# A change to a kernel

A Trainium2 kernel in raw Bass for eight cores. Each change is traced through the code before it is run; then its result is given, and at the end why.

## The inputs

From the reference program:

~~~python
D_MODEL = 2048
BATCH = 4
SEQ = 2048
DEPTH = 1
DEC_BATCH = 128
DEC_SEQ = 4
PAST_LEN = 8192
HEAD_DIM = 64
ATTN_WIDTH = D_MODEL // 2
N_HEADS = ATTN_WIDTH // HEAD_DIM
N_KV_HEADS = max(1, N_HEADS // 8)
GROUP = N_HEADS // N_KV_HEADS
WINDOW = 128
BLOCK = 128
GMLP_WIDTH = D_MODEL - ATTN_WIDTH
GMLP_HEADS = 8
GMLP_HEAD_DIM = GMLP_WIDTH // GMLP_HEADS
CHUNK = 128
D_FF = 4 * D_MODEL
NUM_BUCKETS = 32
MAX_DISTANCE = 128
EPS = 1e-6
Q_COLS = N_HEADS * HEAD_DIM
KV_COLS = N_KV_HEADS * HEAD_DIM
IN_COLS = Q_COLS + 2 * KV_COLS + 2 * GMLP_WIDTH
SPLITS = (Q_COLS, Q_COLS + KV_COLS, Q_COLS + 2 * KV_COLS, Q_COLS + 2 * KV_COLS + GMLP_WIDTH)
def setup_inputs(seed: int = 0) -> dict:
    key = jax.random.key(seed)
    ks = jax.random.split(key, 24)
    f32 = jnp.float32
    def nrm(k, shape, scale):
        return jax.random.normal(k, shape, f32) * scale
    cw = min(WINDOW, PAST_LEN)
    d_s = D_MODEL ** -0.5
    return {
        'x_prompt': nrm(ks[0], (BATCH, SEQ, D_MODEL), 1.0),
        'x_sample': nrm(ks[1], (DEC_BATCH, DEC_SEQ, D_MODEL), 1.0),
        'cache_k': nrm(ks[2], (DEPTH, DEC_BATCH, cw, N_KV_HEADS, HEAD_DIM), 1.0),
        'cache_v': nrm(ks[3], (DEPTH, DEC_BATCH, cw, N_KV_HEADS, HEAD_DIM), 1.0),
        'c_prompt': nrm(ks[4], (BATCH, D_MODEL), 1.0),
        'c_sample': nrm(ks[5], (DEC_BATCH, D_MODEL), 1.0),
        'rel_bias_table': nrm(ks[6], (NUM_BUCKETS, N_HEADS), 0.5),
        'w_ada': nrm(ks[7], (DEPTH, D_MODEL, 6 * D_MODEL), 0.5 * d_s),
        'b_ada': nrm(ks[8], (DEPTH, 6 * D_MODEL), 0.02),
        'g_pre_mix': 1.0 + nrm(ks[9], (DEPTH, D_MODEL), 0.05),
        'w_in': nrm(ks[10], (DEPTH, D_MODEL, IN_COLS), d_s),
        'attn_sinks': nrm(ks[11], (DEPTH, N_HEADS), 1.0),
        'gmlp_v_gain': 1.0 + nrm(ks[12], (DEPTH, GMLP_HEADS, GMLP_HEAD_DIM), 0.05),
        'gmlp_w_s': nrm(ks[13], (DEPTH, GMLP_HEADS, CHUNK, CHUNK), CHUNK ** -0.5),
        'gmlp_b_s': 1.0 + nrm(ks[14], (DEPTH, GMLP_HEADS, CHUNK), 0.05),
        'g_attn_out': 1.0 + nrm(ks[15], (DEPTH, ATTN_WIDTH), 0.05),
        'g_gmlp_out': 1.0 + nrm(ks[16], (DEPTH, GMLP_WIDTH), 0.05),
        'w_out': nrm(ks[17], (DEPTH, D_MODEL, D_MODEL), d_s),
        'g_post_mix': 1.0 + nrm(ks[18], (DEPTH, D_MODEL), 0.05),
        'g_pre_ff': 1.0 + nrm(ks[19], (DEPTH, D_MODEL), 0.05),
        'w_ff1': nrm(ks[20], (DEPTH, D_MODEL, D_FF), d_s),
        'w_ff2': nrm(ks[21], (DEPTH, D_FF, D_MODEL), D_FF ** -0.5),
        'g_post_ff': 1.0 + nrm(ks[22], (DEPTH, D_MODEL), 0.05),
    }
~~~

## The kernel

This version passes the check below. Parts that the changes do not touch are left out, as marked.

~~~python
import math
import numpy as np
import concourse.bass as bass
import concourse.mybir as mybir
from concourse.bass_utils import run_bass_kernel_spmd
F32 = mybir.dt.float32
BF16 = mybir.dt.bfloat16
AF = mybir.ActivationFunctionType
ALU = mybir.AluOpType
AX = mybir.AxisListType
NCORES = 8
D = 2048
TP, TS, TH = 1024, 64, 128
TM = TP + TS
TT = TM + TH
GROUPS = [(0, 512), (512, 512), (1024, 64)]
EPS = 1e-6
NEG = -30000.0
UNITW = 4096
SBUF_BASE = 16512
def build_program():
    nc = bass.Bass("TRN2", target_bir_lowering=False)
    def din(name, shape):
        return nc.dram_tensor(name, list(shape), F32, kind="ExternalInput").ap()
    def dout(name, shape):
        return nc.dram_tensor(name, list(shape), F32, kind="ExternalOutput").ap()
# ... lines 27 to 48 left out
    wff1_d = din("wff1_u", [32, 128, UNITW])
    wff2_d = din("wff2_u", [32, 128, UNITW])
    yT = dout("yT", [D, TM])
# ... lines 52 to 54 left out
    a_dr_t = nc.dram_tensor("a_scr", [16, 383], F32)
    a_dr = a_dr_t.ap()
    x1_dr = nc.dram_tensor("x1_scr", [D, TM], F32).ap()
    def sem(name):
        return nc.alloc_semaphore(name)
    def sb(name, off, shape, dt=F32):
        n = 1
        for s in shape:
            n *= s
        t = nc.alloc_sbuf_tensor_at(name, [128, n], dt, offset=SBUF_BASE + 4 * off).ap()
        if len(shape) == 2:
            t = t.rearrange("p (a b) -> p a b", a=shape[0])
        elif len(shape) == 3:
            t = t.rearrange("p (a b c) -> p a b c", a=shape[0], b=shape[1])
        return t
    ident_f = sb("ident_f", 0, [128])
    ident_b = sb("ident_b", 128, [128], BF16)
    ones_b = sb("ones_b", 192, [128], BF16)
# ... lines 73 to 80 left out
    cf = sb("cf", 2880, [16, 17])
# ... lines 82 to 85 left out
    ring = [sb("ring%d" % i, 3600 + 2048 * i, [UNITW], BF16) for i in range(4)]
    HT = sb("HT", 11792, [16, TT], BF16)
    RBC = sb("RBC", 21520, [TT])
    XT = sb("XT", 22736, [16, TT])
# ... lines 90 to 118 left out
    QT = sb("QT", 29736, [8, TM], BF16)
    KT = sb("KT", 34088, [TT], BF16)
    GUT = sb("GUT", 34696, [8, TM], BF16)
    KOUT = sb("KOUT", 39048, [192])
    GV = sb("GV", 39240, [9, 1024], BF16)
    V = sb("V", 43848, [10, 128], BF16)
# ... lines 125 to 127 left out
    GVOUT = sb("GVOUT", 44488, [1024])
    VOUT = sb("VOUT", 45512, [2, 128])
# ... lines 130 to 133 left out
    MT = sb("MT", 11792, [16, TM], BF16)
    RA = sb("RA", 21520, [TM])
# ... lines 136 to 138 left out
    SQA = [sb("SQA%d" % i, 49096 + 128 * i, [256], BF16) for i in range(2)]
    st2 = [sb("st2_%d" % i, 49352 + 16 * i, [16]) for i in range(3)]
    Vn = sb("Vn", 44488, [16, 128], BF16)
    QS = sb("QS", 45512, [16, 32], BF16)
    SS2 = [sb("SS2_%d" % i, 45768 + 528 * i, [4, 132]) for i in range(2)]
    Ps = [sb("Ps%d" % i, 46824 + 264 * i, [4, 132], BF16) for i in range(2)]
    PTS = sb("PTS", 47352, [4, 32], BF16)
    PTN = sb("PTN", 47416, [4, 32], BF16)
    sst = [sb("sst%d" % i, 47480 + 32 * i, [32]) for i in range(2)]
    SQS = sb("SQS", 47544, [512], BF16)
    GO = [sb("GO%d" % i, 44488 + 512 * i, [4, 128]) for i in range(2)]
    SQG = [sb("SQG%d" % i, 45512 + 256 * i, [4, 128], BF16) for i in range(3)]
    RG = sb("RG", 46288, [TM])
    OT = sb("OT", 22736, [16, TM])
# ... lines 153 to 163 left out
    H2T = sb("H2T", 11792, [16, TM], BF16)
    W2G = [sb("W2G%d" % i, o, [2, 2048], BF16) for i, o in enumerate((7696, 9744, 20496, 49872))]
    W2H = [sb("W2H%d" % i, 11792 + 2048 * i, [2, 2048], BF16) for i in range(4)]
    ACC = sb("ACC", 22736, [16, TM])
    HID = sb("HID", 40144, [16, TM], BF16)
    rl = [sb("rl%d" % i, 48848 + 512 * i, [512]) for i in range(2)]
    sqf = [sb("sqf%d" % i, 40144 + 544 * i, [TM], BF16) for i in range(2)]
    RB4 = sb("RB4", 41232, [TM])
    yo = [sb("yo%d" % i, 42320 + 1088 * i, [TM]) for i in range(3)]
    xf = [sb("xf%d" % i, 45584 + 1088 * i, [TM]) for i in range(3)]
    ftm = [sb("ftm%d" % i, 48848 + 1088 * i, [TM]) for i in range(2)]
    fts = sb("fts", 51024, [64])
    ps = [nc.alloc_psum_tensor("ps%d" % i, [128, 512], F32).ap() for i in range(8)]
    ada_order = [u for i in range(8) for u in (i, 8 + i)] + list(range(16, 48))
    U_WI, U_ADA2, U_WO, U_W1 = 16, 30, 62, 70
    def slot_of(U):
        return U % 4 if U < U_W1 else (U - U_W1) % 2
    def loads_of(U):
        return U // 4 + 1 if U < U_W1 else 18 + (U - U_W1) // 2 + 1
# ... lines 183 to 185 left out
    ld_ring = [sem("ld_ring%d" % i) for i in range(4)]
# ... lines 187 to 198 left out
    st_k, st_v, st_gv, st_y = sem("st_k"), sem("st_v"), sem("st_gv"), sem("st_y")
# ... lines 200 to 209 left out
    wo_mm, wo_a, wo_b, wo_o, wo_sq, wo_ss, wo_rb = (sem("wo_mm"), sem("wo_a"), sem("wo_b"), sem("wo_o"), sem("wo_sq"),
                                                    sem("wo_ss"), sem("wo_rb"))
    rb2_a, rb3_v, rb3_a = sem("rb2_a"), sem("rb3_v"), sem("rb3_a")
    ld_xc, rs_d, x1_sq, x1_ss, st_x1 = [sem("ld_xc%d" % i) for i in range(3)], sem("rs_d"), sem("x1_sq"), sem("x1_ss"), sem("st_x1")
    md_x, md_s, md_d, md_a = sem("md_x"), sem("md_s"), sem("md_d"), sem("md_a")
    ld_w2 = [sem("ld_w2_%d" % i) for i in range(4)]
    f1_mm, f1_a, f1_v, f2_mm, f2_a, f2_v = sem("f1_mm"), sem("f1_a"), sem("f1_v"), sem("f2_mm"), sem("f2_a"), sem("f2_v")
    ff_sq, ff_ss, rb4_v, rb4_a = sem("ff_sq"), sem("ff_ss"), sem("rb4_v"), sem("rb4_a")
    ld_xf, fr_d = [sem("ld_xf%d" % i) for i in range(3)], sem("fr_d")
    st_yo = [sem("st_yo%d" % i) for i in range(3)]
    SSG = [(0, 512), (512, 512), (1024, 192)]
    FM = [("q", c) for c in range(8)] + [("k", 0)] + [("gu", h) for h in range(8)]
    FMG = [(ci, kind, idx, o, n) for ci, (kind, idx) in enumerate(FM)
           for (o, n) in GROUPS + ([(TM, TH)] if kind == "k" else [])]
    NFM = len(FMG)
    TILES = [(t_ * 128, 128) for t_ in range(8)] + [(TP, TS)]
    VTILES = TILES + [(TM, TH)]
    G_KOUT = [g for g, f in enumerate(FMG) if f[1] == "k" and f[3] in (512, 1024)]
    G_GV, G_V = NFM, NFM + 36
    NIN = G_V + 10
    G_VOUT = [G_V + 7, G_V + 8]
    ATT = [(qb, m) for qb in range(8) for m in range(4)]
    def seg(s):
        return modT[:, s * 16:(s + 1) * 16, :]
    def gbc(i):
        return gT[:, i * 16:(i + 1) * 16].unsqueeze(2).broadcast_to([128, 16, 17])
    def bt(ap):
        return ap.rearrange("p (b t) -> p b t", t=4)
    def pair(ap):
        return ap.rearrange("p (a b) -> p a b", a=2)
    def att_dv(idx):
        return 2 * idx + min(idx, 4)
    def sp(e):
# ... lines 243 to 247 left out
        for kc in range(16):
# ... lines 249 to 253 left out
        for b_ in range(16):
            e.dma_start(out=mrep[b_ * 4:(b_ + 1) * 4, :, :], in_=wsT_d[0:4, :, 0:4]).then_inc(ld_mrep, 16)
        e.dma_start(out=bsr[0:1], in_=bs_d.rearrange("o (h i) -> o h i", h=8)).then_inc(ld_bs, 16)
        e.dma_start(out=vgain, in_=vgain_d.partition_broadcast(128)).then_inc(ld_vg, 16)
# ... lines 258 to 285 left out
        for b_ in range(16):
            e.dma_start(out=Vn[0:4, b_, :], in_=V[b_ * 4:(b_ + 1) * 4, 8, :]).then_inc(ld_vn, 16)
        for kc in range(16):
            if kc == 0:
# ... lines 290 to 293 left out
        e.wait_ge(f2_mm, 384)
        for kc in range(16):
            if kc >= 3:
                e.wait_ge(fr_d, 4 * (kc - 3) + 4)
            if kc == 0:
                e.wait_ge(st_x1, 256)
            e.dma_start(out=xf[kc % 3], in_=x1_dr[kc * 128:(kc + 1) * 128, :]).then_inc(ld_xf[kc % 3], 16)
# ... lines 301 to 303 left out
        for i in range(3):
            e.wait_ge(st_yo[i], 16 * len(range(i, 16, 3)))
    def last_group(u):
        return max(g for g, f in enumerate(FMG) if f[0] // 2 == u)
    def pool(e):
        def ring_load(U, src):
            e.dma_start(out=ring[slot_of(U)], in_=src, max_dma_last_dim=4096).then_inc(ld_ring[slot_of(U)], 16)
        def ada_load(n):
            if n >= 48:
                return
            if 4 <= n < 16 or n >= 20:
                e.wait_ge(ada_mm, n - 3)
            elif n >= 16:
                e.wait_ge(in_mm, (G_GV + 18, G_GV + 27, G_V, NIN)[n - 16])
            ring_load(n if n < 16 else U_ADA2 + n - 16, wada_d[ada_order[n]])
        def wi_load(n):
            if n >= 14:
                return
            if n < 4:
                e.wait_ge(ada_mm, 13 + n)
            elif n < 13:
                e.wait_ge(in_mm, last_group(n - 4) + 1)
            else:
                e.wait_ge(in_mm, G_GV + 9)
            ring_load(U_WI + n, wfm_d[n] if n < 9 else wtm_d[n - 9])
        def wo_load(n):
            if n >= 8:
                return
            if n < 4:
                e.wait_ge(ada_mm, 45 + n)
            else:
                e.wait_ge(wo_mm, 12 * (n - 3))
            ring_load(U_WO + n, wout_d[n])
        def w1_load(u):
            if u < 2:
                e.wait_ge(wo_mm, 84 + 12 * u)
            else:
                e.wait_ge(f1_mm, 6 * (u - 1))
            ring_load(U_W1 + u, wff1_d[u])
        def w2_load(g):
            if g == 0:
                e.wait_ge(md_d, 16)
                e.wait_ge(md_a, 16)
            elif g < 7:
                e.wait_ge(f2_mm, 48 * g)
            else:
                e.wait_ge(f1_mm, 192)
            for uu in range(4):
                dst = W2G[uu] if g < 7 else W2H[uu]
                e.dma_start(out=dst.rearrange("p a b -> p (a b)"), in_=wff2_d[g * 4 + uu],
                            max_dma_last_dim=4096).then_inc(ld_w2[uu], 16)
# ... lines 355 to 361 left out
        e.wait_ge(mod_a, 16)
        e.dma_start(out=KcT.rearrange("p a b -> p (a b)"), in_=ckT_d, max_dma_last_dim=4096).then_inc(ld_kc, 16)
        e.dma_start(out=Vc.rearrange("p a b -> p (a b)"), in_=cv_d, max_dma_last_dim=4096).then_inc(ld_vc, 16)
        for n in range(3, 12):
            wi_load(n)
# ... lines 367 to 375 left out
        for t in range(35):
            idx = t - 2
            if 0 <= idx < 32:
# ... lines 379 to 382 left out
                e.wait_ge(att_x, idx + 1)
                e.tensor_tensor(stb[:, 12:16], stb[:, 4:8], stb[:, 8:12], ALU.add).then_inc(att_p, 1)
                e.wait_ge(att_p, 4 * idx + 2)
                e.tensor_tensor(stb[:, 12:16], stb[:, 12:16], mone, ALU.pow).then_inc(att_p, 1)
# ... lines 387 to 396 left out
        for it in range(48):
            m, (o, n) = it // 3, GROUPS[it % 3]
            if it % 6 == 0:
                wo_load(it // 6 + 3)
            e.wait_ge(wo_b, it + 1)
            e.tensor_tensor(OT[:, m, o:o + n], ta[it % 2][:, 0:n], tb[it % 2][:, 0:n], ALU.add).then_inc(wo_o, 1)
        for u in range(4):
            w1_load(u)
        nw1 = 4
        for g in range(8):
            w2_load(g)
            while nw1 < min(10 + 4 * g, 32):
                w1_load(nw1)
                nw1 += 1
    def dve(e):
        def ada_evict(n, bank):
            u = ada_order[n]
            e.wait_ge(ada_mm, n + 1)
            e.tensor_tensor(modT[:, 2 * u:2 * u + 2, :], pair(ps[bank][:, 0:34]),
                            badaT[:, 2 * u:2 * u + 2].unsqueeze(2).broadcast_to([128, 2, 17]), ALU.add).then_inc(ada_ev, 1)
            if n in (23, 39, 47):
                e.wait_ge(ada_ev, n + 1)
            if n == 23:
                e.tensor_tensor(cm, seg(2), gbc(1), ALU.mult).then_inc(cst2, 1)
            if n == 39:
                e.scalar_tensor_tensor(a2, seg(4), 1.0, gbc(2), ALU.add, ALU.mult).then_inc(cst2, 1)
            if n == 47:
                e.tensor_tensor(cf, seg(5), gbc(3), ALU.mult).then_inc(cst2, 1)
        e.wait_ge(ld_c, 80)
        e.tensor_copy(ident_b, ident_f).then_inc(cst_v, 1)
        e.memset(ones_b, 1.0).then_inc(cst_v, 1)
        e.wait_ge(ssx_mm, 16)
        for gi, (o, n) in enumerate(SSG):
# ... lines 430 to 600 left out
        def rg_scale(ti):
            o, n = TILES[ti]
            e.wait_ge(gm_ss, 2 * ti + 2)
            e.tensor_scalar(RG[:, o:o + n], ps[6][:, 0:n], 1.0 / 1024, EPS, ALU.mult, ALU.add).then_inc(gm_rg, 1)
        for ti, (o, n) in enumerate(TILES):
# ... lines 606 to 624 left out
        for it in range(48):
# ... lines 626 to 633 left out
        for gi, (o, n) in enumerate(GROUPS):
# ... lines 635 to 637 left out
        for kc in range(16):
# ... lines 639 to 652 left out
        for gi, (o, n) in enumerate(GROUPS):
# ... lines 654 to 656 left out
        for kc in range(16):
# ... lines 658 to 668 left out
            e.tensor_tensor(bt(H2T[:, kc, TP:TM]), bt(tmpsb),
                            modT[:, 48 + kc, 1:17].unsqueeze(2).broadcast_to([128, 16, 4]), ALU.add).then_inc(md_d, 1)
        def ffn1_square(g):
            for G in range(24 * g, 24 * g + 24):
                hs, (o, n) = (G // 3) % 16, GROUPS[G % 3]
                e.wait_ge(f1_a, G + 1)
                if g >= 2:
                    e.wait_ge(f2_mm, 48 * (g - 1))
                e.tensor_tensor(HID[:, hs, o:o + n], rl[G % 2][:, 0:n], rl[G % 2][:, 0:n], ALU.mult).then_inc(f1_v, 1)
        ffn1_square(0)
        for g in range(8):
            if g < 7:
                ffn1_square(g + 1)
            if g >= 1:
                for G in range(48 * g, 48 * g + 48):
                    m, (o, n) = (G // 3) % 16, GROUPS[G % 3]
                    e.wait_ge(f2_mm, G + 1)
                    if g == 1:
                        e.wait_ge(f2_a, G - 48 + 1)
                    else:
                        e.wait_ge(f2_v, G - 96 + 1)
                    e.tensor_tensor(ACC[:, m, o:o + n], ps[f2_bank(G)][:, 0:n], ACC[:, m, o:o + n], ALU.add).then_inc(f2_v, 1)
        e.wait_ge(ff_ss, 16)
        for gi, (o, n) in enumerate(GROUPS):
            e.tensor_scalar(RB4[:, o:o + n], ps[gi][:, 0:n], 1.0 / D, EPS, ALU.mult, ALU.add).then_inc(rb4_v, 1)
        e.wait_ge(rb4_a, 2)
        e.wait_ge(cst2, 3)
        e.wait_ge(f2_v, 336)
        for kc in range(16):
            x_, t_, y_ = xf[kc % 3], ftm[kc % 2], yo[kc % 3]
            k = 4 * kc
            if kc >= 1:
                e.wait_ge(fr_d, k)
            e.tensor_tensor(t_, ACC[:, kc, :], RB4, ALU.mult).then_inc(fr_d, 1)
            e.wait_ge(fr_d, k + 1)
            e.wait_ge(ld_xf[kc % 3], 16 * (kc // 3 + 1))
            if kc >= 3:
                e.wait_ge(st_yo[kc % 3], 16 * (kc // 3))
            e.scalar_tensor_tensor(y_[:, 0:TP], t_[:, 0:TP], cf[:, kc, 0:1], x_[:, 0:TP], ALU.mult, ALU.add).then_inc(fr_d, 1)
            e.tensor_tensor(bt(fts), bt(t_[:, TP:TM]), cf[:, kc, 1:17].unsqueeze(2).broadcast_to([128, 16, 4]),
                            ALU.mult).then_inc(fr_d, 1)
            e.wait_ge(fr_d, k + 3)
            e.tensor_tensor(y_[:, TP:TM], fts, x_[:, TP:TM], ALU.add).then_inc(fr_d, 1)
    def act(e):
        def rsqrt(ap, done, at=0):
            e.activation(ap, ap, AF.Ln).then_inc(done, 1)
            e.wait_ge(done, at + 1)
            e.activation(ap, ap, AF.Exp, scale=-0.5).then_inc(done, 1)
        e.wait_ge(ld_cT, 16)
        e.activation(siluT, cT, AF.Silu).then_inc(silu_ok, 1)
        for kc in range(16):
            e.wait_ge(ld_x[kc], 16)
            if kc >= 2:
                e.wait_ge(ssx_mm, kc - 1)
            e.activation(sqx[kc % 2], XT[:, kc, :], AF.Square).then_inc(sq_x, 1)
        e.wait_ge(rbc_v, 3)
        rsqrt(RBC, rbc_a)
        for kc in range(16):
# ... lines 727 to 741 left out
        for it in range(36):
# ... lines 743 to 752 left out
        for ti, (o, n) in enumerate(VTILES):
# ... lines 754 to 784 left out
        def samp_exp(grp):
            S, P, st = SS2[grp % 2], Ps[grp % 2], sst[grp % 2]
            e.wait_ge(sm_d, 8 * grp + 4)
            if grp >= 2:
                e.wait_ge(sm_t, grp - 1)
            for l in range(4):
                i = e.activation(P[0:32, l, :], S[0:32, l, :], AF.Exp, bias=st[0:32, l:l + 1],
                                 accum_out=st[0:32, 4 + l:5 + l])
            i.then_inc(sm_a, 1)
            e.wait_ge(sm_d, 8 * grp + 5)
            e.activation(st[0:32, 8:12], st[0:32, 8:12], AF.Exp).then_inc(sm_a, 1)
# ... lines 796 to 808 left out
        for it in range(18):
# ... lines 810 to 816 left out
        for it in range(48):
# ... lines 818 to 824 left out
        for kc in range(16):
            e.wait_ge(rs_d, 4 * kc + 4)
            if kc >= 2:
                e.wait_ge(x1_ss, kc - 1)
            e.activation(sq1[kc % 2], OT[:, kc, :], AF.Square).then_inc(x1_sq, 1)
            e.dma_start(out=x1_dr[kc * 128:(kc + 1) * 128, :], in_=OT[:, kc, :]).then_inc(st_x1, 16)
        e.wait_ge(rb3_v, 3)
        rsqrt(RB3, rb3_a)
        for kc in range(16):
            e.wait_ge(md_x, kc + 1)
            e.activation(H2T[:, kc, 0:TP], tmpb[kc % 2][:, 0:TP], AF.Identity, bias=modT[:, 48 + kc, 0:1],
                         scale=a2[:, kc, 0:1]).then_inc(md_a, 1)
        def ffn1_relu(g):
            for G in range(24 * g, 24 * g + 24):
                n = GROUPS[G % 3][1]
                e.wait_ge(f1_mm, G + 1)
                if G >= 2:
                    e.wait_ge(f1_v, G - 1)
                e.activation(rl[G % 2][:, 0:n], ps[f1_bank(G)][:, 0:n], AF.Relu).then_inc(f1_a, 1)
        e.wait_ge(md_d, 16)
        e.wait_ge(md_a, 16)
        ffn1_relu(0)
        for g in range(8):
            if g < 7:
                ffn1_relu(g + 1)
            if g == 0:
                e.wait_ge(st_x1, 256)
                for G in range(48):
                    m, (o, n) = G // 3, GROUPS[G % 3]
                    e.wait_ge(f2_mm, G + 1)
                    e.activation(ACC[:, m, o:o + n], ps[f2_bank(G)][:, 0:n], AF.Identity).then_inc(f2_a, 1)
        e.wait_ge(f2_mm, 384)
        for m in range(16):
            e.wait_ge(f2_v, 288 + 3 * (m + 1))
            if m >= 2:
                e.wait_ge(ff_ss, m - 1)
            e.activation(sqf[m % 2], ACC[:, m, :], AF.Square).then_inc(ff_sq, 1)
        e.wait_ge(rb4_v, 3)
        rsqrt(RB4, rb4_a)
        for kc in range(16):
            e.wait_ge(fr_d, 4 * kc + 4)
            e.dma_start(out=yT[kc * 128:(kc + 1) * 128, :], in_=yo[kc % 3]).then_inc(st_yo[kc % 3], 16)
    def f1_seq(G):
        g = G // 24
        return G if g == 0 else 24 + (g - 1) * 72 + G % 24
    def f2_seq(G):
        g = G // 48
        return 24 + g * 72 + (24 if g < 7 else 0) + G % 48
    def f1_bank(G):
        return f1_seq(G) % 8
    def f2_bank(G):
        return f2_seq(G) % 8
    FFN_SEQ = {f1_seq(G): (1, G) for G in range(192)} | {f2_seq(G): (2, G) for G in range(384)}
    def pe(e):
        def ada_unit(n, bank):
            U = n if n < 16 else U_ADA2 + n - 16
            w = ring[slot_of(U)].rearrange("p (k j c) -> p k j c", k=16, j=2)
            e.wait_ge(ld_ring[slot_of(U)], 16 * loads_of(U))
            if 2 <= n < 16:
                e.wait_ge(ada_ev, n - 1)
            elif n >= 16:
                e.wait_ge(ada_ev, n)
            for j in range(2):
                for kc in range(16):
                    i = e.matmul(ps[bank][:, j * 17:(j + 1) * 17], w[:, kc, j, :], siluT[:, kc, :], start=kc == 0, stop=kc == 15)
            i.then_inc(ada_mm, 1)
        e.wait_ge(cst_v, 2)
        for kc in range(16):
# ... lines 893 to 901 left out
        def in_bank(g):
            if g == 0:
                e.wait_ge(rbc_v, 3)
            if g == 3:
                e.wait_ge(tab_v, 4)
            if g == 6:
                e.wait_ge(ada_ev, 16)
            if g >= 8:
                e.wait_ge(in_ev, g - 7)
            if g - 8 in G_KOUT:
                e.wait_ge(kout_v, G_KOUT.index(g - 8) + 1)
            return ps[g % 8]
        e.wait_ge(mod_d, 16)
        e.wait_ge(mod_a, 16)
        for g, (ci, kind, idx, o, n) in enumerate(FMG):
            U = U_WI + ci // 2
# ... lines 918 to 923 left out
        for u in range(5):
            U = U_WI + 9 + u
# ... lines 926 to 949 left out
        def att_transpose(idx):
            ptb = ps[4].bitcast(BF16)
            e.wait_ge(att_p, 4 * idx + 4)
            if idx >= 1:
                e.wait_ge(att_cp, idx)
            for s in range(4):
                for kb in range(2):
                    i = e.transpose(ptb[:, (2 * s + kb) * 128:(2 * s + kb + 1) * 128], Pb[idx % 3][:, s, kb * 128:(kb + 1) * 128], ident_b)
            i.then_inc(att_tr, 1)
# ... lines 959 to 971 left out
        def att_sumsq(idx):
            qb, m = ATT[idx]
            e.wait_ge(att_o, idx + 1)
            if m == 0 and qb >= 1:
                e.wait_ge(att_ra, qb)
            for j in range(2):
                i = e.matmul(ps[6][:, 0:128], ones_b, SQA[idx % 2][:, j * 128:(j + 1) * 128], start=m == 0 and j == 0,
                             stop=m == 3 and j == 1)
            i.then_inc(att_fin, 1)
# ... lines 981 to 995 left out
        def samp_qk(grp):
            if grp >= 2:
                e.wait_ge(sm_d, 8 * (grp - 2) + 2)
            for l in range(4):
                b_, kvh = 2 * grp + l // 2, l % 2
                hp, base = slice(kvh * 64, kvh * 64 + 64), (l // 2) * 256
                bank, lh = ps[(grp % 2) * 2 + kvh], QS[kvh * 64:kvh * 64 + 64, b_, :]
                e.matmul(bank[0:32, base:base + 128], lh, KcT[hp, b_, :], start=True, stop=True)
                i = e.matmul(bank[0:32, base + 128:base + 132], lh, KT[hp, TP + b_ * 4:TP + b_ * 4 + 4], start=True, stop=True)
                if l >= 2:
                    i.then_inc(sm_s, 1)
# ... lines 1007 to 1038 left out
        def gm_sumsq(it):
            ti, hh = it // 2, it % 2
            n = TILES[ti][1]
            e.wait_ge(gm_sq, it + 1)
            if hh == 0:
                if ti == 0:
                    e.wait_ge(smo_ra, 1)
                else:
                    e.wait_ge(gm_rg, ti)
            for h4 in range(4):
                i = e.matmul(ps[6][:, 0:n], ones_b, SQG[it % 3][:, h4, 0:n], start=hh == 0 and h4 == 0, stop=hh == 1 and h4 == 3)
            i.then_inc(gm_ss, 1)
        e.wait_ge(gv_o, 36)
        e.wait_ge(ws_v, 8)
        for ti, (o, n) in enumerate(TILES):
# ... lines 1054 to 1074 left out
        def wo_sumsq(it):
            m, gi, n = it // 3, it % 3, GROUPS[it % 3][1]
            e.wait_ge(wo_sq, it + 1)
            e.matmul(ps[5 + gi][:, 0:n], ones_b, sqo[it % 3][:, 0:n], start=m == 0, stop=m == 15).then_inc(wo_ss, 1)
# ... lines 1079 to 1081 left out
        for it in range(48):
            m, (o, n) = it // 3, GROUPS[it % 3]
            U = U_WO + m // 2
            w = ring[slot_of(U)].rearrange("p (k j c) -> p k j c", k=16, j=2)
            e.wait_ge(ld_ring[slot_of(U)], 16 * loads_of(U))
            for h in range(2):
                k = 2 * it + h
                if k >= 5:
                    if h == 0:
                        e.wait_ge(wo_b, (k - 6) // 2 + 1)
                    else:
                        e.wait_ge(wo_a, (k - 5) // 2 + 1)
                for kc in range(8 * h, 8 * h + 8):
                    i = e.matmul(ps[k % 5][:, 0:n], w[:, kc, m % 2, :], MT[:, kc, o:o + n], start=kc == 8 * h, stop=kc == 8 * h + 7)
                i.then_inc(wo_mm, 1)
            if it >= 2:
                wo_sumsq(it - 2)
        wo_sumsq(46)
        wo_sumsq(47)
        e.wait_ge(wo_b, 48)
        for kc in range(16):
            e.wait_ge(x1_sq, kc + 1)
# ... lines 1104 to 1106 left out
        def ffn_bank(s):
            if s >= 8:
                k, G = FFN_SEQ[s - 8]
                if k == 1:
                    e.wait_ge(f1_a, G + 1)
                elif G < 48:
                    e.wait_ge(f2_a, G + 1)
                else:
                    e.wait_ge(f2_v, G - 48 + 1)
            return ps[s % 8]
        def ffn1(g):
            for G in range(24 * g, 24 * g + 24):
                j, (o, n) = G // 3, GROUPS[G % 3]
                U = U_W1 + j // 2
                w = ring[slot_of(U)].rearrange("p (k j c) -> p k j c", k=16, j=2)
                e.wait_ge(ld_ring[slot_of(U)], 16 * loads_of(U))
                pt = ffn_bank(f1_seq(G))
                for kc in range(16):
                    i = e.matmul(pt[:, 0:n], w[:, kc, j % 2, :], H2T[:, kc, o:o + n], start=kc == 0, stop=kc == 15)
                i.then_inc(f1_mm, 1)
        def ffn2(g):
            e.wait_ge(f1_v, 24 * (g + 1))
            W = W2G if g < 7 else W2H
            for G in range(48 * g, 48 * g + 48):
                m, (o, n) = (G // 3) % 16, GROUPS[G % 3]
                pt = ffn_bank(f2_seq(G))
                for k8 in range(8):
                    if G == 48 * g and k8 % 2 == 0:
                        e.wait_ge(ld_w2[k8 // 2], 16 * (g + 1))
                    i = e.matmul(pt[:, 0:n], W[k8 // 2][:, k8 % 2, m * 128:(m + 1) * 128], HID[:, (g * 8 + k8) % 16, o:o + n],
                                 start=k8 == 0, stop=k8 == 7)
                i.then_inc(f2_mm, 1)
# ... lines 1139 to 1141 left out
        for g in range(8):
            if g < 7:
                ffn1(g + 1)
            ffn2(g)
        e.wait_ge(f2_v, 336)
        for m in range(16):
            e.wait_ge(ff_sq, m + 1)
            for gi, (o, n) in enumerate(GROUPS):
                i = e.matmul(ps[gi][:, 0:n], ones_b, sqf[m % 2][:, o:o + n], start=m == 0, stop=m == 15)
            i.then_inc(ff_ss, 1)
# ... lines 1152 to 1158 left out
def _t5_bucket_np(n):
    n = np.maximum(n, 0)
    nf = np.maximum(n, 1).astype(np.float32)
    large = 16 + (np.log(nf / np.float32(16)) / np.float32(math.log(8.0)) * np.float32(16)).astype(np.int32)
    large = np.minimum(large, 31)
    return np.where(n < 16, n, large)
def _units_kjc(w, nu):
    return np.ascontiguousarray(w.reshape(16, 128, nu, 2, 128).transpose(2, 1, 0, 3, 4).reshape(nu, 128, UNITW))
_PROGRAM = {}
def kernel(x_prompt, x_sample, cache_k, cache_v, c_prompt, c_sample, rel_bias_table, w_ada, b_ada,
# ... lines 1169 to 1191 left out
    for kc in range(16):
# ... lines 1193 to 1200 left out
    wff2_u = np.ascontiguousarray(np.asarray(w_ff2, f32)[0].reshape(32, 2, 128, 2048).transpose(0, 2, 1, 3).reshape(32, 128, UNITW))
    def fm16(g):
        return np.asarray(g, f32).reshape(16, 128).T
# ... lines 1204 to 1268 left out
~~~

## The check

Each version is built for the chip and then run in the instruction-level simulator with its race detector on. The run must end, and the outputs must be finite and agree with the reference within bounds. A version can fail by a data race, a semaphore race, a deadlock, NaN or inf, wrong values, a read of memory that it has not written, or a refusal by the build. The simulator fills memory that was never written with NaN and refuses most reads of bytes that still belong to an earlier tile.

## Change 1, to the kernel above

~~~diff
--- before.py
+++ after.py
@@ -162,24 +162,26 @@
     tmpb = [sb("tmpb%d" % i, 48912 + 1088 * i, [TM]) for i in range(2)]
     tmpsb = sb("tmpsb", 51088, [64])
     H2T = sb("H2T", 11792, [16, TM], BF16)
-    W2G = [sb("W2G%d" % i, o, [2, 2048], BF16) for i, o in enumerate((7696, 9744, 20496, 49872))]
-    W2H = [sb("W2H%d" % i, 11792 + 2048 * i, [2, 2048], BF16) for i in range(4)]
+    FSLOT = [7696, 9744, 3600, 5648, 20496, 49872]
+    fring = [sb("fring%d" % i, o, [UNITW], BF16) for i, o in enumerate(FSLOT)]
     ACC = sb("ACC", 22736, [16, TM])
     HID = sb("HID", 40144, [16, TM], BF16)
     rl = [sb("rl%d" % i, 48848 + 512 * i, [512]) for i in range(2)]
-    sqf = [sb("sqf%d" % i, 40144 + 544 * i, [TM], BF16) for i in range(2)]
-    RB4 = sb("RB4", 41232, [TM])
-    yo = [sb("yo%d" % i, 42320 + 1088 * i, [TM]) for i in range(3)]
-    xf = [sb("xf%d" % i, 45584 + 1088 * i, [TM]) for i in range(3)]
-    ftm = [sb("ftm%d" % i, 48848 + 1088 * i, [TM]) for i in range(2)]
-    fts = sb("fts", 51024, [64])
+    x1t = ([sb("x1t%d" % i, 11792 + 1088 * i, [TM]) for i in range(8)]
+           + [sb("x1t%d" % (8 + i), 40144 + 1088 * i, [TM]) for i in range(4)]
+           + [sb("x1t%d" % (12 + i), 48848 + 1088 * i, [TM]) for i in range(4)])
+    x1a = sb("x1a", 11792, [8, TM])
+    x1b = sb("x1b", 40144, [4, TM])
+    x1c = sb("x1c", 48848, [4, TM])
+    sqf = [sb("sqf%d" % i, 20496 + 256 * i, [512], BF16) for i in range(3)]
+    RB4 = sb("RB4", 21264, [TM])
     ps = [nc.alloc_psum_tensor("ps%d" % i, [128, 512], F32).ap() for i in range(8)]
     ada_order = [u for i in range(8) for u in (i, 8 + i)] + list(range(16, 48))
-    U_WI, U_ADA2, U_WO, U_W1 = 16, 30, 62, 70
+    U_WI, U_ADA2, U_WO = 16, 30, 62
     def slot_of(U):
-        return U % 4 if U < U_W1 else (U - U_W1) % 2
+        return U % 4
     def loads_of(U):
-        return U // 4 + 1 if U < U_W1 else 18 + (U - U_W1) // 2 + 1
+        return U // 4 + 1
     ld_c = sem("ld_c")
     ld_x = [sem("ld_x%d" % i) for i in range(16)]
     ld_cT = sem("ld_cT")
@@ -212,11 +214,11 @@
     rb2_a, rb3_v, rb3_a = sem("rb2_a"), sem("rb3_v"), sem("rb3_a")
     ld_xc, rs_d, x1_sq, x1_ss, st_x1 = [sem("ld_xc%d" % i) for i in range(3)], sem("rs_d"), sem("x1_sq"), sem("x1_ss"), sem("st_x1")
     md_x, md_s, md_d, md_a = sem("md_x"), sem("md_s"), sem("md_d"), sem("md_a")
-    ld_w2 = [sem("ld_w2_%d" % i) for i in range(4)]
+    ld_f = [sem("ld_f%d" % i) for i in range(6)]
     f1_mm, f1_a, f1_v, f2_mm, f2_a, f2_v = sem("f1_mm"), sem("f1_a"), sem("f1_v"), sem("f2_mm"), sem("f2_a"), sem("f2_v")
     ff_sq, ff_ss, rb4_v, rb4_a = sem("ff_sq"), sem("ff_ss"), sem("rb4_v"), sem("rb4_a")
-    ld_xf, fr_d = [sem("ld_xf%d" % i) for i in range(3)], sem("fr_d")
-    st_yo = [sem("st_yo%d" % i) for i in range(3)]
+    ld_res, fr_u, fr_s, fr_v, fr_p = sem("ld_res"), sem("fr_u"), sem("fr_s"), sem("fr_v"), sem("fr_p")
+    fr_f, fr_c, fr_cp = sem("fr_f"), sem("fr_c"), sem("fr_cp")
     SSG = [(0, 512), (512, 512), (1024, 192)]
     FM = [("q", c) for c in range(8)] + [("k", 0)] + [("gu", h) for h in range(8)]
     FMG = [(ci, kind, idx, o, n) for ci, (kind, idx) in enumerate(FM)
@@ -229,6 +231,35 @@
     NIN = G_V + 10
     G_VOUT = [G_V + 7, G_V + 8]
     ATT = [(qb, m) for qb in range(8) for m in range(4)]
+    TAIL = [(0, 512), (512, 384), (896, 192)]
+    CBLK = [(0, 8), (8, 12), (12, 16)]
+    LAG = 4
+    FSEQ = [(1, G) for G in range(24)]
+    for g_ in range(8):
+        if g_ < 7:
+            FSEQ += [(1, G) for G in range(24 * (g_ + 1), 24 * (g_ + 2))]
+        FSEQ += [(2, G) for G in range(48 * g_, 48 * (g_ + 1))]
+    FBANK, FPREV, last_in = {}, {}, {}
+    for s_, key in enumerate(FSEQ):
+        b_ = s_ % 8 if key < (2, 336) else (key[1] - 336) % 6
+        FBANK[key], FPREV[key] = b_, last_in.get(b_)
+        last_in[b_] = key
+        if key == (2, 335):
+            SS_PREV = [last_in[6], last_in[7]]
+    F_W1, F_W2, FUNITS = {}, {}, []
+    for g_ in range(-1, 8):
+        if g_ < 7:
+            for u_ in range(4 * (g_ + 1), 4 * (g_ + 2)):
+                F_W1[u_] = len(FUNITS)
+                FUNITS.append((1, u_))
+        if g_ >= 0:
+            for u_ in range(4 * g_, 4 * (g_ + 1)):
+                F_W2[u_] = len(FUNITS)
+                FUNITS.append((2, u_))
+    def f2_job(G):
+        if G < 336:
+            return (G // 3) % 16, GROUPS[G % 3]
+        return (G - 336) % 16, TAIL[(G - 336) // 16]
     def seg(s):
         return modT[:, s * 16:(s + 1) * 16, :]
     def gbc(i):
@@ -239,6 +270,16 @@
         return ap.rearrange("p (a b) -> p a b", a=2)
     def att_dv(idx):
         return 2 * idx + min(idx, 4)
+    def c_add(e, m0, m1, x1, x0, done, at):
+        o = TAIL[2][0]
+        k = m1 - m0
+        pr, sa = ACC[:, m0:m1, o:TP], ACC[:, m0:m1, TP:TM]
+        e.tensor_tensor(pr, pr, RB4[:, o:TP].unsqueeze(1).broadcast_to([128, k, TP - o]), ALU.mult).then_inc(done, 1)
+        e.tensor_tensor(sa, sa, RB4[:, TP:TM].unsqueeze(1).broadcast_to([128, k, TS]), ALU.mult).then_inc(done, 1)
+        e.wait_ge(done, at + 1)
+        e.tensor_tensor(pr, pr, x1[:, x0:x0 + k, o:TP], ALU.add).then_inc(done, 1)
+        e.wait_ge(done, at + 2)
+        e.tensor_tensor(sa, sa, x1[:, x0:x0 + k, TP:TM], ALU.add).then_inc(done, 1)
     def sp(e):
         e.dma_start(out=ident_f, in_=ident_d).then_inc(ld_c, 16)
         e.dma_start(out=gT, in_=gT_d).then_inc(ld_c, 16)
@@ -291,18 +332,37 @@
             if kc >= 3:
                 e.wait_ge(rs_d, 4 * (kc - 3) + 4)
             e.dma_start(out=xc[kc % 3], in_=xT[kc * 128:(kc + 1) * 128, 0:TM]).then_inc(ld_xc[kc % 3], 16)
-        e.wait_ge(f2_mm, 384)
-        for kc in range(16):
-            if kc >= 3:
-                e.wait_ge(fr_d, 4 * (kc - 3) + 4)
-            if kc == 0:
-                e.wait_ge(st_x1, 256)
-            e.dma_start(out=xf[kc % 3], in_=x1_dr[kc * 128:(kc + 1) * 128, :]).then_inc(ld_xf[kc % 3], 16)
+        e.wait_ge(st_x1, 256)
+        e.wait_ge(f1_mm, 192)
+        for kc in range(8):
+            e.dma_start(out=x1t[kc], in_=x1_dr[kc * 128:(kc + 1) * 128, :]).then_inc(ld_res, 16)
+        e.wait_ge(f2_mm, 336)
+        e.wait_ge(f1_v, 192)
+        for kc in range(8, 16):
+            e.dma_start(out=x1t[kc], in_=x1_dr[kc * 128:(kc + 1) * 128, :]).then_inc(ld_res, 16)
+        for ti in range(2):
+            o, n = TAIL[ti]
+            for m in range(16):
+                if ti == 0:
+                    e.wait_ge(fr_p, m + 1)
+                elif m % 2 == 0:
+                    e.wait_ge(fr_p, 16 + m // 2 + 1)
+                else:
+                    e.wait_ge(fr_v, m // 2 + 1)
+                e.dma_start(out=yT[m * 128:(m + 1) * 128, o:o + n], in_=ACC[:, m, o:o + n]).then_inc(st_y, 16)
+        o, n = TAIL[2]
+        for blk, (m0, m1) in enumerate(CBLK):
+            if blk < 2:
+                e.wait_ge(fr_c, 4 * blk + 4)
+            else:
+                e.wait_ge(fr_cp, 4)
+            for m in range(m0, m1, 4):
+                e.dma_start(out=yT[m * 128:(m + 4) * 128, o:o + n].rearrange("(a p) t -> p a t", p=128),
+                            in_=ACC[:, m:m + 4, o:o + n]).then_inc(st_y, 16)
         e.wait_ge(st_k, 16)
         e.wait_ge(st_v, 32)
         e.wait_ge(st_gv, 16)
-        for i in range(3):
-            e.wait_ge(st_yo[i], 16 * len(range(i, 16, 3)))
+        e.wait_ge(st_y, 36 * 16)
     def last_group(u):
         return max(g for g, f in enumerate(FMG) if f[0] // 2 == u)
     def pool(e):
@@ -334,24 +394,22 @@
             else:
                 e.wait_ge(wo_mm, 12 * (n - 3))
             ring_load(U_WO + n, wout_d[n])
-        def w1_load(u):
-            if u < 2:
-                e.wait_ge(wo_mm, 84 + 12 * u)
-            else:
-                e.wait_ge(f1_mm, 6 * (u - 1))
-            ring_load(U_W1 + u, wff1_d[u])
-        def w2_load(g):
-            if g == 0:
+        def ffn_load(f):
+            if f < 4:
+                e.wait_ge(wo_mm, 60 + 12 * f)
+            elif f == 4:
+                e.wait_ge(wo_b, 48)
+            elif f == 5:
                 e.wait_ge(md_d, 16)
                 e.wait_ge(md_a, 16)
-            elif g < 7:
-                e.wait_ge(f2_mm, 48 * g)
             else:
-                e.wait_ge(f1_mm, 192)
-            for uu in range(4):
-                dst = W2G[uu] if g < 7 else W2H[uu]
-                e.dma_start(out=dst.rearrange("p a b -> p (a b)"), in_=wff2_d[g * 4 + uu],
-                            max_dma_last_dim=4096).then_inc(ld_w2[uu], 16)
+                k, u = FUNITS[f - 6]
+                if k == 1:
+                    e.wait_ge(f1_mm, 6 * (u + 1))
+                else:
+                    e.wait_ge(f2_mm, 12 * (u + 1))
+            k, u = FUNITS[f]
+            e.dma_start(out=fring[f % 6], in_=wff1_d[u] if k == 1 else wff2_d[u], max_dma_last_dim=4096).then_inc(ld_f[f % 6], 16)
         e.memset(mhalf, -0.5).then_inc(cst_g, 1)
         e.memset(mone, -1.0).then_inc(cst_g, 1)
         for n in range(16):
@@ -400,14 +458,19 @@
                 wo_load(it // 6 + 3)
             e.wait_ge(wo_b, it + 1)
             e.tensor_tensor(OT[:, m, o:o + n], ta[it % 2][:, 0:n], tb[it % 2][:, 0:n], ALU.add).then_inc(wo_o, 1)
-        for u in range(4):
-            w1_load(u)
-        nw1 = 4
-        for g in range(8):
-            w2_load(g)
-            while nw1 < min(10 + 4 * g, 32):
-                w1_load(nw1)
-                nw1 += 1
+        for f in range(64):
+            ffn_load(f)
+        for ti in range(2):
+            o, n = TAIL[ti]
+            for m in range(0, 16, ti + 1):
+                e.wait_ge(fr_u, 16 * ti + m + 1)
+                e.wait_ge(ld_res, 256)
+                e.tensor_tensor(ACC[:, m, o:o + n], ACC[:, m, o:o + n], x1t[m][:, o:o + n], ALU.add).then_inc(fr_p, 1)
+        m0, m1 = CBLK[2]
+        e.wait_ge(rb4_a, 6)
+        e.wait_ge(fr_f, 16)
+        e.wait_ge(fr_s, 1)
+        c_add(e, m0, m1, x1c, 0, fr_cp, 0)
     def dve(e):
         def ada_evict(n, bank):
             u = ada_order[n]
@@ -675,40 +738,56 @@
                 if g >= 2:
                     e.wait_ge(f2_mm, 48 * (g - 1))
                 e.tensor_tensor(HID[:, hs, o:o + n], rl[G % 2][:, 0:n], rl[G % 2][:, 0:n], ALU.mult).then_inc(f1_v, 1)
+        def ffn2_add(G):
+            m, (o, n) = f2_job(G)
+            e.wait_ge(f2_mm, G + 1)
+            if G < 96:
+                e.wait_ge(f2_a, G - 48 + 1)
+            elif G < 336:
+                e.wait_ge(f2_v, G - 96 + 1)
+            elif G % 16 == 0:
+                e.wait_ge(f2_v, 288)
+            e.tensor_tensor(ACC[:, m, o:o + n], ps[FBANK[(2, G)]][:, 0:n], ACC[:, m, o:o + n], ALU.add).then_inc(f2_v, 1)
         ffn1_square(0)
         for g in range(8):
             if g < 7:
                 ffn1_square(g + 1)
-            if g >= 1:
+            if 1 <= g < 7:
                 for G in range(48 * g, 48 * g + 48):
-                    m, (o, n) = (G // 3) % 16, GROUPS[G % 3]
-                    e.wait_ge(f2_mm, G + 1)
-                    if g == 1:
-                        e.wait_ge(f2_a, G - 48 + 1)
-                    else:
-                        e.wait_ge(f2_v, G - 96 + 1)
-                    e.tensor_tensor(ACC[:, m, o:o + n], ps[f2_bank(G)][:, 0:n], ACC[:, m, o:o + n], ALU.add).then_inc(f2_v, 1)
-        e.wait_ge(ff_ss, 16)
-        for gi, (o, n) in enumerate(GROUPS):
-            e.tensor_scalar(RB4[:, o:o + n], ps[gi][:, 0:n], 1.0 / D, EPS, ALU.mult, ALU.add).then_inc(rb4_v, 1)
-        e.wait_ge(rb4_a, 2)
+                    ffn2_add(G)
+        def rb4_scale(ti):
+            o, n = TAIL[ti]
+            e.wait_ge(ff_ss, 16 * (ti + 1))
+            e.tensor_scalar(RB4[:, o:o + n], ps[6 + ti % 2][:, 0:n], 1.0 / D, EPS, ALU.mult, ALU.add).then_inc(rb4_v, 1)
+        def y_scale(ti, m):
+            o, n = TAIL[ti]
+            e.wait_ge(rb4_a, 2 * ti + 2)
+            e.scalar_tensor_tensor(ACC[:, m, o:o + n], ACC[:, m, o:o + n], cf[:, m, 0:1], RB4[:, o:o + n], ALU.mult,
+                                   ALU.mult).then_inc(fr_u, 1)
+            if ti == 1 and m % 2 == 1:
+                e.wait_ge(fr_u, 16 * ti + m + 1)
+                e.wait_ge(ld_res, 256)
+                e.tensor_tensor(ACC[:, m, o:o + n], ACC[:, m, o:o + n], x1t[m][:, o:o + n], ALU.add).then_inc(fr_v, 1)
         e.wait_ge(cst2, 3)
-        e.wait_ge(f2_v, 336)
-        for kc in range(16):
-            x_, t_, y_ = xf[kc % 3], ftm[kc % 2], yo[kc % 3]
-            k = 4 * kc
-            if kc >= 1:
-                e.wait_ge(fr_d, k)
-            e.tensor_tensor(t_, ACC[:, kc, :], RB4, ALU.mult).then_inc(fr_d, 1)
-            e.wait_ge(fr_d, k + 1)
-            e.wait_ge(ld_xf[kc % 3], 16 * (kc // 3 + 1))
-            if kc >= 3:
-                e.wait_ge(st_yo[kc % 3], 16 * (kc // 3))
-            e.scalar_tensor_tensor(y_[:, 0:TP], t_[:, 0:TP], cf[:, kc, 0:1], x_[:, 0:TP], ALU.mult, ALU.add).then_inc(fr_d, 1)
-            e.tensor_tensor(bt(fts), bt(t_[:, TP:TM]), cf[:, kc, 1:17].unsqueeze(2).broadcast_to([128, 16, 4]),
-                            ALU.mult).then_inc(fr_d, 1)
-            e.wait_ge(fr_d, k + 3)
-            e.tensor_tensor(y_[:, TP:TM], fts, x_[:, TP:TM], ALU.add).then_inc(fr_d, 1)
+        for ti in range(3):
+            for m in range(16):
+                ffn2_add(336 + 16 * ti + m)
+                if ti >= 1 and m == 2:
+                    rb4_scale(ti - 1)
+                if ti >= 1 and m >= LAG:
+                    y_scale(ti - 1, m - LAG)
+            if ti >= 1:
+                for m in range(16 - LAG, 16):
+                    y_scale(ti - 1, m)
+        e.wait_ge(ff_sq, 48)
+        sa = ACC[:, :, TP:TM].rearrange("p m (b t) -> p m b t", t=4)
+        e.tensor_tensor(sa, sa, cf[:, :, 1:17].unsqueeze(3).broadcast_to([128, 16, 16, 4]), ALU.mult).then_inc(fr_s, 1)
+        rb4_scale(2)
+        e.wait_ge(fr_s, 1)
+        e.wait_ge(fr_f, 16)
+        e.wait_ge(rb4_a, 6)
+        c_add(e, 0, 8, x1a, 0, fr_c, 0)
+        c_add(e, 8, 12, x1b, 0, fr_c, 4)
     def act(e):
         def rsqrt(ap, done, at=0):
             e.activation(ap, ap, AF.Ln).then_inc(done, 1)
@@ -840,7 +919,7 @@
                 e.wait_ge(f1_mm, G + 1)
                 if G >= 2:
                     e.wait_ge(f1_v, G - 1)
-                e.activation(rl[G % 2][:, 0:n], ps[f1_bank(G)][:, 0:n], AF.Relu).then_inc(f1_a, 1)
+                e.activation(rl[G % 2][:, 0:n], ps[FBANK[(1, G)]][:, 0:n], AF.Relu).then_inc(f1_a, 1)
         e.wait_ge(md_d, 16)
         e.wait_ge(md_a, 16)
         ffn1_relu(0)
@@ -852,29 +931,20 @@
                 for G in range(48):
                     m, (o, n) = G // 3, GROUPS[G % 3]
                     e.wait_ge(f2_mm, G + 1)
-                    e.activation(ACC[:, m, o:o + n], ps[f2_bank(G)][:, 0:n], AF.Identity).then_inc(f2_a, 1)
-        e.wait_ge(f2_mm, 384)
-        for m in range(16):
-            e.wait_ge(f2_v, 288 + 3 * (m + 1))
-            if m >= 2:
-                e.wait_ge(ff_ss, m - 1)
-            e.activation(sqf[m % 2], ACC[:, m, :], AF.Square).then_inc(ff_sq, 1)
-        e.wait_ge(rb4_v, 3)
-        rsqrt(RB4, rb4_a)
-        for kc in range(16):
-            e.wait_ge(fr_d, 4 * kc + 4)
-            e.dma_start(out=yT[kc * 128:(kc + 1) * 128, :], in_=yo[kc % 3]).then_inc(st_yo[kc % 3], 16)
-    def f1_seq(G):
-        g = G // 24
-        return G if g == 0 else 24 + (g - 1) * 72 + G % 24
-    def f2_seq(G):
-        g = G // 48
-        return 24 + g * 72 + (24 if g < 7 else 0) + G % 48
-    def f1_bank(G):
-        return f1_seq(G) % 8
-    def f2_bank(G):
-        return f2_seq(G) % 8
-    FFN_SEQ = {f1_seq(G): (1, G) for G in range(192)} | {f2_seq(G): (2, G) for G in range(384)}
+                    e.activation(ACC[:, m, o:o + n], ps[FBANK[(2, G)]][:, 0:n], AF.Identity).then_inc(f2_a, 1)
+        for ti in range(3):
+            o, n = TAIL[ti]
+            for m in range(16):
+                it = 16 * ti + m
+                e.wait_ge(f2_v, 288 + it + 1)
+                if it >= 3:
+                    e.wait_ge(ff_ss, it - 2)
+                e.activation(sqf[it % 3][:, 0:n], ACC[:, m, o:o + n], AF.Square).then_inc(ff_sq, 1)
+                if ti == 2:
+                    e.wait_ge(ff_sq, it + 1)
+                    e.activation(ACC[:, m, o:TP], ACC[:, m, o:TP], AF.Identity, scale=cf[:, m, 0:1]).then_inc(fr_f, 1)
+            e.wait_ge(rb4_v, ti + 1)
+            rsqrt(RB4[:, o:o + n], rb4_a, 2 * ti)
     def pe(e):
         def ada_unit(n, bank):
             U = n if n < 16 else U_ADA2 + n - 16
@@ -1104,51 +1174,60 @@
             for gi, (o, n) in enumerate(GROUPS):
                 i = e.matmul(ps[gi][:, 0:n], ones_b, sq1[kc % 2][:, o:o + n], start=kc == 0, stop=kc == 15)
             i.then_inc(x1_ss, 1)
-        def ffn_bank(s):
-            if s >= 8:
-                k, G = FFN_SEQ[s - 8]
-                if k == 1:
-                    e.wait_ge(f1_a, G + 1)
-                elif G < 48:
-                    e.wait_ge(f2_a, G + 1)
-                else:
-                    e.wait_ge(f2_v, G - 48 + 1)
-            return ps[s % 8]
+        def bank_read(key):
+            k, G = key
+            if k == 1:
+                e.wait_ge(f1_a, G + 1)
+            elif G < 48:
+                e.wait_ge(f2_a, G + 1)
+            else:
+                e.wait_ge(f2_v, G - 48 + 1)
         def ffn1(g):
             for G in range(24 * g, 24 * g + 24):
                 j, (o, n) = G // 3, GROUPS[G % 3]
-                U = U_W1 + j // 2
-                w = ring[slot_of(U)].rearrange("p (k j c) -> p k j c", k=16, j=2)
-                e.wait_ge(ld_ring[slot_of(U)], 16 * loads_of(U))
-                pt = ffn_bank(f1_seq(G))
+                f = F_W1[j // 2]
+                w = fring[f % 6].rearrange("p (k j c) -> p k j c", k=16, j=2)
+                if G % 6 == 0:
+                    e.wait_ge(ld_f[f % 6], 16 * (f // 6 + 1))
+                if FPREV[(1, G)]:
+                    bank_read(FPREV[(1, G)])
                 for kc in range(16):
-                    i = e.matmul(pt[:, 0:n], w[:, kc, j % 2, :], H2T[:, kc, o:o + n], start=kc == 0, stop=kc == 15)
+                    i = e.matmul(ps[FBANK[(1, G)]][:, 0:n], w[:, kc, j % 2, :], H2T[:, kc, o:o + n], start=kc == 0, stop=kc == 15)
                 i.then_inc(f1_mm, 1)
-        def ffn2(g):
-            e.wait_ge(f1_v, 24 * (g + 1))
-            W = W2G if g < 7 else W2H
-            for G in range(48 * g, 48 * g + 48):
-                m, (o, n) = (G // 3) % 16, GROUPS[G % 3]
-                pt = ffn_bank(f2_seq(G))
-                for k8 in range(8):
-                    if G == 48 * g and k8 % 2 == 0:
-                        e.wait_ge(ld_w2[k8 // 2], 16 * (g + 1))
-                    i = e.matmul(pt[:, 0:n], W[k8 // 2][:, k8 % 2, m * 128:(m + 1) * 128], HID[:, (g * 8 + k8) % 16, o:o + n],
-                                 start=k8 == 0, stop=k8 == 7)
-                i.then_inc(f2_mm, 1)
+        def ffn2_group(G, g):
+            m, (o, n) = f2_job(G)
+            f = F_W2[4 * g + m // 4]
+            w = fring[f % 6].rearrange("p (k c) -> p k c", k=8)
+            if m % 4 == 0:
+                e.wait_ge(ld_f[f % 6], 16 * (f // 6 + 1))
+            bank_read(FPREV[(2, G)])
+            for k8 in range(8):
+                i = e.matmul(ps[FBANK[(2, G)]][:, 0:n], w[:, k8, (m % 4) * 128:(m % 4 + 1) * 128],
+                             HID[:, (g * 8 + k8) % 16, o:o + n], start=k8 == 0, stop=k8 == 7)
+            i.then_inc(f2_mm, 1)
+        def ff_sumsq(it):
+            ti, m = it // 16, it % 16
+            n = TAIL[ti][1]
+            e.wait_ge(ff_sq, it + 1)
+            if m == 0:
+                if ti < 2:
+                    bank_read(SS_PREV[ti])
+                else:
+                    e.wait_ge(rb4_v, 1)
+            e.matmul(ps[6 + ti % 2][:, 0:n], ones_b, sqf[it % 3][:, 0:n], start=m == 0, stop=m == 15).then_inc(ff_ss, 1)
         e.wait_ge(md_d, 16)
         e.wait_ge(md_a, 16)
         ffn1(0)
         for g in range(8):
             if g < 7:
                 ffn1(g + 1)
-            ffn2(g)
-        e.wait_ge(f2_v, 336)
-        for m in range(16):
-            e.wait_ge(ff_sq, m + 1)
-            for gi, (o, n) in enumerate(GROUPS):
-                i = e.matmul(ps[gi][:, 0:n], ones_b, sqf[m % 2][:, o:o + n], start=m == 0, stop=m == 15)
-            i.then_inc(ff_ss, 1)
+            e.wait_ge(f1_v, 24 * (g + 1))
+            for G in range(48 * g, 48 * g + 48):
+                ffn2_group(G, g)
+                if G >= 338:
+                    ff_sumsq(G - 338)
+        ff_sumsq(46)
+        ff_sumsq(47)
     with nc.Block() as block:
         block.tensor(pe)
         block.scalar(act)
@@ -1198,7 +1277,7 @@
     perm = np.array(perm)
     wout_u = _units_kjc(np.asarray(w_out, f32)[0][perm, :], 8)
     wff1_u = _units_kjc(np.asarray(w_ff1, f32)[0], 32)
-    wff2_u = np.ascontiguousarray(np.asarray(w_ff2, f32)[0].reshape(32, 2, 128, 2048).transpose(0, 2, 1, 3).reshape(32, 128, UNITW))
+    wff2_u = np.ascontiguousarray(np.asarray(w_ff2, f32)[0].reshape(8, 8, 128, 4, 512).transpose(0, 3, 2, 1, 4).reshape(32, 128, UNITW))
     def fm16(g):
         return np.asarray(g, f32).reshape(16, 128).T
     gT = np.ascontiguousarray(np.concatenate([fm16(g_pre_mix[0]), fm16(g_post_mix[0]), fm16(g_pre_ff[0]), fm16(g_post_ff[0])], axis=1))
~~~

### Trace

**Step 1. The hunks in order.**
- Tiles: W2G, W2H, xf, yo, ftm and fts go. fring (6 slots), x1t (16) with views x1a/x1b/x1c, three sqf and a moved RB4 arrive. slot_of and loads_of lose the FFN arm.
- Semaphores: ld_f[6], ld_res, fr_u, fr_s, fr_v, fr_p, fr_f, fr_c, fr_cp replace ld_w2, ld_xf, fr_d, st_yo.
- Tables: TAIL, CBLK, FSEQ, FBANK, FPREV, SS_PREV, F_W1, F_W2, FUNITS, f2_job, c_add.
- sp: x1 reloads go to x1t, and the yT stores come from ACC.
- pool: one ffn_load stream, then residual adds and c_add.
- dve: ffn2_add, rb4_scale, y_scale and a final block.
- act: FBANK reads, squares per tail tile, prompt scaling, rsqrt per tile.
- pe: bank_read, ffn2_group, sumsq interleaved in g=7.
- host: w_ff2 is laid out in 512-column units.

**Step 2. Space and aliasing (words).** fring: 7696 is ring2, 9744 ring3, 3600 ring0, 5648 ring1, then 20496..22544 and 49872..51920. H2T is 11792..20496, ACC 22736..40144, HID 40144..48848, rl 48848..49872. x1t 12..15 ends at 48848+4352=53200, so the last byte is 16512+212800=229312, under 224 KiB=229376. It fits, 64 bytes under that.

**Step 3. Early weight loads.** wo unit n sits in slot (62+n)%4, so units 4..7 are in ring2, ring3, ring0, ring1. Each unit has six iterations of two increments. `e.wait_ge(wo_mm, 60 + 12 * f)` gives 60, 72, 84, 96, exactly the ends of units 4, 5, 6, 7, matching fring0..3. f=5 (over tmpb, 48912..51088) waits for md_d and md_a at 16. f=4 (20496..22544) waits only `wo_b, 48`, where the old code waited for md_d. RA at 21520 lies under it. The offsets of ta, tb, sqo, xc, sq1 and RB3 are in lines left out, so whether one of them lies there stays open; no printed line puts one there.

**Step 4. Unit stream.** FUNITS: w1 0..3 at f 0..3, w1 4..7 at 4..7, w2 0..3 at 8..11, and on to w1 28..31 at 52..55, w2 24..27 at 56..59, w2 28..31 at 60..63. Load f waits for unit f-6: f=6 waits f1_mm 6; f=14 follows unit 8 (w2 u0), f2_mm 12; f=63 follows f=57 (w2 u25), f2_mm 312. A w2 unit covers four m by three groups, G=12u..12u+11, so 12(u+1) is right for g<7. Do g=7 units, consumed in another order, ever gate a load? The largest gate is unit 57, in g=6, so no. PE consumes in FUNITS order, so the in-order pool queue cannot block a needed load. The ld_f counts 16*(f//6+1) are full multiples, one load in flight per slot.

**Step 5. Weight layout.** reshape(8,8,128,4,512).transpose(0,3,2,1,4) is g, u, p, k8, c. ffn2_group reads `w[:, k8, (m % 4) * 128:...]` in unit 4g+m//4. Row g*1024+k8*128+p meets HID slot (8g+k8)%16. Values agree.

**Step 6. PSUM banks.** g=7 begins at s=24+7*72=528, divisible by 8. SS_PREV is (2,334), (2,335), in banks 6 and 7. Tail groups use banks 0..5; G=336 follows s=520, (2,328), so f2_v 281; G=342 follows 336, f2_v 289. Sumsq tile 0 waits f2_v 287, tile 1 waits 288, and tile 2 reuses bank 6 after `rb4_v, 1`. FPREV is None only for the first eight ffn1 groups, and `if FPREV[(1, G)]` skips those. Each sumsq bank holds one accumulation chain, so its start flag, which by the Trainium skill's PSUM page clears the has_written bits of a whole bank in the quadrants written, damages no neighbour.

**Step 7. Could the interleaved tail deadlock?** After group 338 PE runs sumsq(0), needing ff_sq 1, so f2_v 289, so the add of 336: already issued. Act blocks after it=15 on rb4_v 1. DVE issues it after add 354, needing f2_mm 355 and ff_ss 16. PE does sumsq(15) at G=353 and group 354 before sumsq(16), which is the first to need the blocked Act. It resolves. Tile 1 repeats this at 370 with ff_ss 32. At the end sumsq(46) and (47) give ff_ss 48, rb4_v 3, rb4_a 6. Act's `ff_ss, it - 2` frees the sqf slot of it-3; at it=47 that is 45, sumsq(44) at G=382.

**Step 8. x1t over live tiles.** x1t 0..7 cover H2T after f1_mm 192. x1t 8..11 end at 44496, which is HID slots 0..7; g=6 read those last and f2_mm 336 closes it, while g=7 reads slots 8..15. x1t 12..15 cover rl (f1_v 192) and fring5, whose last unit f=59 is w2 u27, done at f2_mm 336. sqf and RB4 (20496..22352) sit on fring4, last unit f=58; Act's first write needs f2_v 289. The x1_dr reads wait for st_x1 256. ld_res is waited only at its total, 256.

**Step 9. In-place ACC.** y_scale(0,m) overwrites ACC after rb4_a 2, which follows all squares of the tile through ff_ss 16. Pool adds after fr_u m+1. For tile 1, pool takes even m (fr_p 17..24) and DVE odd m (fr_v 1..8). The sp waits give fr_p 16+m//2+1 and fr_v m//2+1: m=0 is 17, m=15 is 8. They agree.

**Step 10. Last block.** Act scales columns 896..1024 after its own ff_sq wait, and DVE scales 1024..1088 after ff_sq 48, so the bytes are disjoint. Does Act read cf before it is ordered? DVE passes `e.wait_ge(cst2, 3)` before the adds that raise f2_v to 289, and Act waits for those. The four-dimensional view has three free dims, legal for a tensor_tensor, whose layout takes three 3-D patterns. c_add waits at+1 and at+2 before the x1 adds; the second DVE call uses at=4. Pool waits rb4_a 6, fr_f 16 and fr_s 1. x1a, x1b and x1c match m 0..7, 8..11, 12..15.

**Step 11. Stores.** 32 single stores plus 2+1+1 grouped ones make 36, matching `st_y, 36 * 16`. The grouped yT view and `ACC[:, m:m + 4, o:o + n]` are both [128,4,192]. TAIL covers 0..1088 without a gap.

**Step 12. Weighing.** No printed line gives a fault. The riskiest new access is the fring4 load at 20496, closed for RA by the wo_b wait as far as shown, with hidden tiles the remaining doubt. The next is x1t 8..15 over HID and fring5, closed by `e.wait_ge(f2_mm, 336)` and `e.wait_ge(f1_v, 192)`. The forecast is a pass; should it fail, a data race on the fring4 bytes is the likeliest way.

Verdict before the run: it passes the check (chance of passing: 77 in 100).

### Result

The version read memory that it had not written, or went out of bounds.

~~~text
RuntimeError: Attempt to read data for sbuf tensor x1a_195 (id: 158) accessed memory that's potentially conflicting with
  - x1t0_179 (line 64, 
~~~

## Trying a fix

The message names a read through `x1a` of bytes that `x1t0` holds; it is cut after `(line 64,`. Change 1 makes both with `sb`, and `sb` calls `alloc_sbuf_tensor_at` each time, so `x1a` is a second tensor at offset 11792, no view of `x1t[0]`. The reloads write only `x1t[kc]`. Pool and DVE read the first two tail tiles through `x1t[m]`, which is consistent. `c_add(e, 0, 8, x1a, 0, fr_c, 0)` then reads through a tensor nobody has written, whose bytes belong to `x1t0` to `x1t7`. Its wait on `fr_f` implies `ld_res` 256, so order is not what is missing. `x1b` over `x1t8` to `x1t11` and `x1c` over `x1t12` to `x1t15` repeat the slip. The repair needs one owner per byte: allocate the three blocks and slice `x1t` from them, which leaves every use unchanged.

~~~diff
--- before.py
+++ after.py
@@ -168,10 +168,8 @@
     HID = sb("HID", 40144, [16, TM], BF16)
     rl = [sb("rl%d" % i, 48848 + 512 * i, [512]) for i in range(2)]
-    x1t = ([sb("x1t%d" % i, 11792 + 1088 * i, [TM]) for i in range(8)]
-           + [sb("x1t%d" % (8 + i), 40144 + 1088 * i, [TM]) for i in range(4)]
-           + [sb("x1t%d" % (12 + i), 48848 + 1088 * i, [TM]) for i in range(4)])
     x1a = sb("x1a", 11792, [8, TM])
     x1b = sb("x1b", 40144, [4, TM])
     x1c = sb("x1c", 48848, [4, TM])
+    x1t = [x1a[:, i, :] for i in range(8)] + [x1b[:, i, :] for i in range(4)] + [x1c[:, i, :] for i in range(4)]
     sqf = [sb("sqf%d" % i, 20496 + 256 * i, [512], BF16) for i in range(3)]
     RB4 = sb("RB4", 21264, [TM])
@@ -471,4 +469,5 @@
         e.wait_ge(fr_f, 16)
         e.wait_ge(fr_s, 1)
+        e.wait_ge(ld_res, 256)
         c_add(e, m0, m1, x1c, 0, fr_cp, 0)
     def dve(e):
@@ -787,4 +786,5 @@
         e.wait_ge(fr_f, 16)
         e.wait_ge(rb4_a, 6)
+        e.wait_ge(ld_res, 256)
         c_add(e, 0, 8, x1a, 0, fr_c, 0)
         c_add(e, 8, 12, x1b, 0, fr_c, 4)
~~~

Loads and both kinds of read now go through the same three tensors, at the old offsets and sizes, so the last byte is still 229312. The two added waits on `ld_res` at 256 only repeat what Pool and DVE already passed in the tail tiles, so they cannot deadlock. What remains is a fault hidden behind the first read of `x1a`: the last additions, their stores, or a race reported only at the end. The counts traced there agree, so a pass is likely. Chance of passing: 84 in 100.

The patched version passed the check.

The pass confirms that shared tensors end the refusal for all three blocks. The new waits on `ld_res` order nothing new: Pool and DVE each wait for 256 earlier, in the tail tiles. Addresses and transfers are as before, so the patch only quiets the check and gives up no part of the change; the waits could be left out, though the patched version was not run on a chip.

## Why change 1 failed

The rule, stated in the check, is that most reads of bytes still belonging to an earlier tile are refused. Before the change each `xf` tile was loaded and read under one name. Only the checker objects, by the code: names do not reach the chip, and the data is ordered. Once the full total of sixteen loads has arrived, their data has landed, by the Trainium skill's DMA page.

The trace in hindsight. Step 10 stopped short at "x1a, x1b and x1c match m 0..7, 8..11, 12..15." The ranges are right, but it checked the index ranges only, and assumed that a tensor placed over another at equal offsets may be read under either name. Step 8 likewise examined what x1t overlies from earlier phases and never listed x1a, x1b and x1c as further tensors on those bytes. Step 1 called them views, which is false: each is a tensor of its own. A search of the printed code for a load into any of the three finds none.

Step 12's "No printed line gives a fault" is false for the same reason. It named a data race on the fring4 bytes as the likeliest failure. The patched version keeps that load and its `wo_b` wait unchanged, so the simulator found no race there. The 64 bytes of step 2, counted to 224 KiB, and the f2_mm gate of 312 in step 4 hold on recounting.

To carry over. When a change lays a wide tensor over several small ones at the same offsets, list for each name its writers and readers; under this checker most reads through one name are refused while the bytes still belong to another, even where the addresses agree; a name that is read but never written is the plainest case.
